# A change to a kernel

A Trainium2 kernel in raw Bass. Each change is traced through the code before it is run; then its result is given, and at the end why.

## The inputs

From the reference program:

~~~python
D_MODEL = 1024
BATCH = 1
SEQ = 128
DEPTH = 1
DEC_BATCH = 1
DEC_SEQ = 2048
PAST_LEN = 256
GRID_W = 64
MIX_WIDTH = D_MODEL
POOL_WINDOWS = (2, 4, 8, 16)
POOL_WIDTH = MIX_WIDTH // 4
POOL_GROUP = POOL_WIDTH // len(POOL_WINDOWS)
ATTN_WIDTH = MIX_WIDTH - POOL_WIDTH
N_HEADS = 6
HEAD_DIM = ATTN_WIDTH // (2 * N_HEADS)
V_DIM = 2 * HEAD_DIM
IN_WIDTH = POOL_WIDTH + 3 * ATTN_WIDTH
N_EXPERTS = 16
CAPACITY_FACTOR = 2
D_EXPERT = D_MODEL
ROPE_BASE = 10000.0
EPS = 1e-6
Q_BLOCK = 128
kernel_name = "hybrid_pool_diffattn_ec_moe_diffusion_step"
_drawn_inputs = setup_inputs
def setup_inputs(seed: int = 0) -> dict:
    key = jax.random.key(seed)
    ks = jax.random.split(key, 32)
    f32 = jnp.float32
    nrm = lambda k, shape, s: jax.random.normal(k, shape, f32) * s
    D = D_MODEL
    return {
        "x_prompt": nrm(ks[0], (BATCH, SEQ, D), 1.0),
        "x_sample": nrm(ks[1], (DEC_BATCH, DEC_SEQ, D), 1.0),
        "cache_k": nrm(ks[2], (DEC_BATCH, DEPTH, PAST_LEN, N_HEADS, 2, HEAD_DIM), 1.0),
        "cache_v": nrm(ks[3], (DEC_BATCH, DEPTH, PAST_LEN, N_HEADS, V_DIM), 1.0),
        "c": nrm(ks[4], (DEC_BATCH, D), 1.0),
        "c_ctx": nrm(ks[5], (D,), 1.0),
        "norm1_g": 1.0 + nrm(ks[6], (DEPTH, D), 0.02),
        "norm2_g": 1.0 + nrm(ks[7], (DEPTH, D), 0.02),
        "w_ada": nrm(ks[8], (DEPTH, D, 6 * D), 0.5 * D ** -0.5),
        "b_ada": nrm(ks[9], (DEPTH, 6 * D), 0.02),
        "w_in": nrm(ks[10], (DEPTH, D, IN_WIDTH), D ** -0.5),
        "q_norm_g": 1.0 + nrm(ks[11], (DEPTH, HEAD_DIM), 0.02),
        "k_norm_g": 1.0 + nrm(ks[12], (DEPTH, HEAD_DIM), 0.02),
        "lambda_q1": nrm(ks[13], (DEPTH, HEAD_DIM), 0.1),
        "lambda_k1": nrm(ks[14], (DEPTH, HEAD_DIM), 0.1),
        "lambda_q2": nrm(ks[15], (DEPTH, HEAD_DIM), 0.1),
        "lambda_k2": nrm(ks[16], (DEPTH, HEAD_DIM), 0.1),
        "subln_g": 1.0 + nrm(ks[17], (DEPTH, V_DIM), 0.02),
        "w_pool": nrm(ks[18], (DEPTH, len(POOL_WINDOWS), POOL_GROUP, POOL_GROUP), POOL_GROUP ** -0.5),
        "pool_scale": 1.0 + nrm(ks[19], (DEPTH, POOL_WIDTH), 0.1),
        "w_out": nrm(ks[20], (DEPTH, MIX_WIDTH, D), MIX_WIDTH ** -0.5),
        "w_router": nrm(ks[21], (DEPTH, D, N_EXPERTS), D ** -0.5),
        "w_gate": nrm(ks[22], (DEPTH, N_EXPERTS, D, D_EXPERT), D ** -0.5),
        "w_up": nrm(ks[23], (DEPTH, N_EXPERTS, D, D_EXPERT), D ** -0.5),
        "w_down": nrm(ks[24], (DEPTH, N_EXPERTS, D_EXPERT, D), D_EXPERT ** -0.5),
    }
def setup_inputs(seed=0):
    import zlib
    import numpy as np
    out = dict(_drawn_inputs(seed))
    spreads = {}
    factors = {'cache_k': 6.348,
     'cache_v': 5.296,
     'norm1_g': 2.875,
     'norm2_g': 8.0,
     'q_norm_g': 8.0,
     'k_norm_g': 3.16,
     'lambda_q1': 8.0,
     'lambda_k1': 8.0,
     'lambda_q2': 8.0,
     'lambda_k2': 8.0,
     'subln_g': 8.0,
     'pool_scale': 4.328}
    for name, (base, spread) in spreads.items():
        noise = np.random.default_rng([zlib.crc32(name.encode()), seed]).standard_normal(out[name].shape)
        drawn = base * np.exp(spread * noise) if base else spread * noise
        out[name] = __import__('jax').numpy.asarray(drawn.astype(out[name].dtype))
    for name, factor in factors.items():
        out[name] = (out[name] * factor).astype(out[name].dtype)
    return out
~~~

## The kernel

This version passes the check below. Parts that the changes do not touch are left out, as marked.

~~~python
from contextlib import ExitStack
import numpy as np
import concourse.bass as bass
from concourse import mybir
F32 = mybir.dt.float32
F32R = mybir.dt.float32r
BF16 = mybir.dt.bfloat16
U32 = mybir.dt.uint32
ALU = mybir.AluOpType
ACT = mybir.ActivationFunctionType
AX = mybir.AxisListType.X
P = 128
D = 1024
KD = D // P
T = 2048
TP = 128
NS = T // P
NT = NS + 1
PAST = 256
NPAST = PAST // P
H = 6
HD = 64
POOL = 256
WINDOWS = (2, 4, 8, 16)
KEYS = PAST + T
GRID_W = 64
EPS = 1e-6
LAMBDA_INIT = 0.2
NE = 16
CAP = 2 * T // NE
CAPP = 2 * TP // NE
# ... lines 32 to 43 stand in the diff
class Bag:
    pass
class Slot:
    def __init__(self, h, i, j=None, odd=0, first=None):
        self.h, self.j, self.odd, self.first = h, j, odd, first
        self.i = i if j is None else first + 2 * j + odd
        ref = i if j is None else first + odd
        self.par = parity(h, ref)
        self.prev_par = 1 - self.par if ref or h >= 2 else 0
        self.zero = j is None and i == 0
        self.front, self.back, self.qkv, self.kq = kinds(h, ref)
def parity(h, i):
    return (max(h, 1) - 1 + i) % 2
def kinds(h, i):
    front = None if h < 1 or h > H else ("prompt" if i == NS else "sample")
    if i:
        back = None if h < 1 or h > H else "sample"
    else:
        back = "prompt" if h >= 2 else None
    return front, back, h < H, (h < H if i else 1 <= h <= H)
def previous(s):
    if s.j is not None:
        return Slot(s.h, None, s.j, s.odd - 1, s.first)
    if s.i:
        return Slot(s.h, s.i - 1)
    return Slot(s.h - 1, NS) if s.h else None
def late(s):
    return s.h == H and not s.zero
def all_steps():
    return [(h, i) for h in range(H + 1) for i in range(NT)] + [(H + 1, 0)]
class Event:
    def __init__(self, sem, per, par=None, sync=None):
        self.sem, self.par, self.sync = sem, par, sync
        self.per, self.start, total = {}, {}, 0
        for step in all_steps():
            n = per(*step, *kinds(*step))
            if par is not None and parity(*step) != par:
                n = 0
            self.start[step], self.per[step] = total, n
            total += n
        self.total = total
    def before(self, s):
        if s.j is None:
            return self.start[(s.h, s.i)]
        base = self.start[(s.h, s.first + s.odd)]
        pair = self.per[(s.h, s.first)] + self.per[(s.h, s.first + 1)]
        return base + pair * s.j if pair else base
    def wait(self, eng, s, k=0):
        value = self.before(s) + k
        if isinstance(value, int):
            if value > 0:
                eng.wait_ge(self.sem, value)
        else:
            assert self.start[(s.h, s.first + s.odd)] + k > 0
            eng.wait_ge(self.sem, value)
            if self.sync and eng is self.sync[0]:
                eng.sem_inc(self.sync[1], 1)
PIECES_FROM, PIECES = 3, 12
PIECE = KD * 3 * P // PIECES
def run_steps(eng, h, body):
    first = PIECES_FROM + (2 if h <= 1 else 0)
    for i in range(first):
        body(Slot(h, i))
    with eng.Fori(0, (NS - 1 - first) // 2) as j:
        for odd in range(2):
            body(Slot(h, None, j, odd, first))
    for i in range(NS - 1, NT):
        body(Slot(h, i))
def stage_heads(nc, g, io, outs, held):
    GROUPS = ((0, 1024), (1024, KEYS))
    LAST_GROUPS = ((0, 1024), (1024, 2048), (2048, KEYS))
    BLOCKS = KEYS // P
    TGROUPS = [[0, 1]] + [list(range(b, b + 4)) for b in range(2, BLOCKS, 4)]
    ACT_COPIES = 4
    W3 = 3 * P
    sems = []
    with ExitStack() as ctx:
        def sb(name, shape, dt=F32):
            return ctx.enter_context(nc.sbuf_tensor(name, shape, dt))
        def lent(name, width):
            with nc.sbuf_tensor(name, [P, width], F32) as x:
                return x[:]
        def sem(name):
            sems.append(held.enter_context(nc.semaphore(name)))
            return sems[-1]
# ... lines 129 to 162 left out
        on = sb("on", [P, P])
# ... lines 164 to 222 left out
        ps_s = ctx.enter_context(nc.psum_tensor("ps_s", [P, 5 * 512], F32))
        ps_t = ctx.enter_context(nc.psum_tensor("ps_t", [P, 2, 512], F32))
        ps_m = ctx.enter_context(nc.psum_tensor("ps_m", [P, 512], F32))
# ... lines 226 to 280 left out
        spent, g.spent = g.spent, sems
        block = ctx.enter_context(nc.Block())
# ... lines 283 to 286 left out
        def pieces(s):
            return (s.j is not None or PIECES_FROM <= s.i < NS - 1) and 1 <= s.h < H - 1
# ... lines 289 to 307 left out
        @block.sync
        def _(sp):
# ... lines 310 to 312 left out
            def load_queries(t, prior):
                if t.front == "sample":
                    s_ready.wait(sp, prior, 0)
                    if t.j is None and t.i < 2:
# ... lines 317 to 428 left out
            def first_pass(s):
# ... lines 430 to 437 left out
                if p is not None and p.kq:
# ... lines 439 to 448 left out
            def load_half(t, prior):
                if prior is not None:
# ... lines 451 to 461 left out
            def body(s):
# ... lines 463 to 467 left out
                if s.j is not None:
# ... lines 469 to 473 left out
                if t.h == H and 1 < t.i < NS if t.j is None else t.h == H:
# ... lines 475 to 480 left out
                elif p.back:
                    save_out(p)
                if s.j is None and s.i < 3 and s.h + 1 < H:
# ... lines 484 to 496 left out
                if s.h == H - 1 and s.j is None and s.i == 2:
# ... lines 498 to 520 left out
        @block.tensor
        def _(pe):
            def scores(s, c):
# ... lines 524 to 535 left out
                for n, (lo, hi) in enumerate(groups_of(s)):
                    if c == 1 and s.front == "sample":
                        exp_done.wait(pe, s, n + 1)
                    elif s.front == "sample" and not s.zero:
# ... lines 540 to 549 left out
                    for first, last in parts_of:
# ... lines 551 to 554 left out
                        elif first > lo and c == 0 and s.back == "prompt":
# ... lines 556 to 564 left out
            def turn(s, n):
# ... lines 566 to 568 left out
                if s.j is None and s.i == 2 and n == 0 and s.h < H:
# ... lines 570 to 575 left out
                elif n >= 2:
# ... lines 577 to 582 left out
            def weighted(s, n):
# ... lines 584 to 589 left out
                if n == 0:
                    qk_copied.wait(pe, s)
                    v_copied.wait(pe, s)
                    mod2_done.wait(pe, s, 1 if late(s) and (s.j is not None or s.i < NS) else 0)
# ... lines 594 to 608 left out
            def project(s, ks):
                if ks[0] == 0:
# ... lines 611 to 619 left out
                    if free is not None:
# ... lines 621 to 719 left out
            def mix_pool(n):
# ... lines 721 to 725 left out
                elif n >= 6 and n % 2:
# ... lines 727 to 765 left out
            def late_body(s):
# ... lines 767 to 771 left out
                if s.j is not None or s.i < NS:
# ... lines 773 to 793 left out
            def body(s):
# ... lines 795 to 818 left out
                if not ahead and s.h == H and (s.j is not None or s.i < NS):
# ... lines 820 to 824 left out
                elif s.back:
# ... lines 826 to 828 left out
                if s.j is None and s.i == 1 and s.h < H:
# ... lines 830 to 845 left out
        @block.scalar
        def _(act):
            def copy_turned(s, n):
                aT_ready.wait(act, s, n + 1)
                if s.h == 1 and s.j is None and s.i == 1 and n == 0:
# ... lines 851 to 896 left out
            def copy_projected(s):
# ... lines 898 to 901 left out
                if s.j is None and s.i == NS:
# ... lines 903 to 943 left out
            def high_pooled(n):
# ... lines 945 to 949 left out
                elif n and not in_cat_b(n):
# ... lines 951 to 975 left out
            def late_body(s):
# ... lines 977 to 980 left out
                if s.j is not None or s.i < NS:
# ... lines 982 to 989 left out
            def body(s):
# ... lines 991 to 1010 left out
                if s.j is None and s.i == 1 and s.h < H:
# ... lines 1012 to 1016 left out
                if s.h == H - 1 and s.j is None and s.i == NS - 1:
# ... lines 1018 to 1023 left out
                if s.j is None and s.i == 1 and s.h < H:
# ... lines 1025 to 1046 left out
        @block.gpsimd
        def _(pool):
# ... lines 1049 to 1052 left out
            def rotate(s):
# ... lines 1054 to 1056 left out
                elif s.h == 1 and s.zero:
# ... lines 1058 to 1090 left out
            def body(s):
                if s.h == H - 1 and s.j is None and s.i == 2:
                    qkv_ready.wait(pool, s)
                    nc.gpsimd.memset(w_lent[:, 4096:6144], 0.0).then_inc(blk_zero, 1)
                if s.h == H - 1 and s.j is None and s.i == NS - 1:
# ... lines 1096 to 1125 left out
        @block.vector
        def _(dve):
# ... lines 1128 to 1343 left out
            def late_body(s):
# ... lines 1345 to 1371 left out
                if s.j is None and s.i == NS:
# ... lines 1373 to 1385 left out
            def body(s):
# ... lines 1387 to 1432 left out
                if s.j is None and s.i == 1 and s.h < H:
# ... lines 1434 to 1486 left out
def stage_output(nc, g, io, outs, held):
    LOOP_FROM, LOOP_PAIRS = 3, 6
    sems = []
    with ExitStack() as ctx:
        def sb(name, shape, dt=F32):
            return ctx.enter_context(nc.sbuf_tensor(name, shape, dt))
        def sem(name):
            sems.append(held.enter_context(nc.semaphore(name)))
            return sems[-1]
# ... lines 1496 to 1514 left out
        ps_y = ctx.enter_context(nc.psum_tensor("ps_y", [P, 2, 2, 512], F32))
        ps_t = ctx.enter_context(nc.psum_tensor("o_ps_t", [P, 2, 512], F32))
        ps_l = ctx.enter_context(nc.psum_tensor("ps_l", [P, 512], F32))
# ... lines 1518 to 1537 left out
        spent, g.spent = g.spent, sems
        block = ctx.enter_context(nc.Block())
        @block.sync
        def _(sp):
            def hold(sem_, value):
                wait_positive(sp, sem_, value)
                if not isinstance(value, int):
                    sp.sem_inc(passed, 1)
            def tile_of(t):
                return bass.ds(t, 1)
            def load(t, par, prompt, before):
                hold(y_ready, t - 1)
                sp.dma_start(cat[:, par].bitcast(F32).rearrange("p k l c -> p (k l c)"),
                             g.cat[tile_of(t)].rearrange("o p k l c -> (o p) (k l c)")).then_inc(cat_in[par], 16)
                hold(x1_done, t - 1)
                src = io["x_prompt"][0] if prompt else io["x_sample"][0].rearrange("(t p) d -> t p d", p=P)[
                    tile_of(t)].rearrange("o p d -> (o p) d")
                sp.dma_start(xt[:, par, :], src).then_inc(x_in[par], 16)
            def store(t, par, prompt, before):
                hold(x1_done, t + 1)
                dst = outs["y_prompt"][0] if prompt else outs["y_sample"][0].rearrange("(t p) d -> t p d", p=P)[
                    tile_of(t)].rearrange("o p d -> (o p) d")
                sp.dma_start(dst, x1[:, par, :]).then_inc(x1_saved[par], 16)
                hold(h2_done, t + 1)
                sp.dma_start(g.h2.rearrange("(t p) d -> t p d", p=P)[tile_of(t)].rearrange("o p d -> (o p) d"),
                             h2[:, par, :]).then_inc(h2_saved[par], 16)
            def body(t, par, prompt, before):
                if isinstance(t, int):
                    if t + 1 < NT:
                        load(t + 1, 1 - par, int(t + 1 == NS), (t + 1) // 2)
                else:
                    load(t + 1, 1 - par, 0, None)
                store(t, par, prompt, before)
            for k in range(KD):
                sp.dma_start(w_raw[:, k, :], io["w_out"][0, k * P:k * P + P, :]).then_inc(wraw_in[k], 16)
                if k == 0:
                    load(0, 0, 0, 0)
            for b in range(2):
                for n, at in enumerate((2, 3, 4)):
                    sp.dma_start(rows[:, b, n, :], g.mod[b, at * D:at * D + D].partition_broadcast(P)).then_inc(rows_in, 16)
            sp.dma_start(g2[:], io["norm2_g"][0].partition_broadcast(P)).then_inc(rows_in, 16)
            sp.dma_start(w_router[:], io["w_router"][0].rearrange("(k p) e -> p k e", p=P)).then_inc(router_in, 16)
            run_tiles(sp, body)
            for q in range(2):
                sp.wait_ge(x1_saved[q], 16 * ((NT + 1 - q) // 2))
                sp.wait_ge(h2_saved[q], 16 * ((NT + 1 - q) // 2))
        @block.tensor
        def _(pe):
            def turn(t, par):
                wait_positive(pe, h2_done, t + 1)
                wait_positive(pe, h2T_done, 2 * t)
                for half in range(2):
                    for k in range(4 * half, 4 * half + 4):
                        mm = nc.tensor.transpose(ps_t[:, half, (k % 4) * P:(k % 4) * P + P], h2[:, par, k * P:k * P + P],
                                                 g.ident[:])
                    mm.then_inc(h2T_ready, 1)
            def logits(t, par):
                if isinstance(t, int) and t == 0:
                    pe.wait_ge(router_in, 16)
                wait_positive(pe, h2T_done, 2 * t + 2)
                wait_positive(pe, lexp_done, t)
                wait_positive(pe, lmax_done, t)
                for k in range(KD):
                    mm = nc.tensor.matmul(ps_l[:, 0:NE], h2T[:, k, :], w_router[:, k, :], start=(k == 0),
                                          stop=(k == KD - 1))
                mm.then_inc(logits_ready, 1)
            def body(t, par, prompt, before):
                wait_positive(pe, cat_in[par], 16 * before + 16)
                wait_positive(pe, gated, 2 * t - 2)
                for k in range(KD):
                    if isinstance(t, int) and t == 0:
                        pe.wait_ge(whi, k + 1)
                        pe.wait_ge(wlo, k + 1)
                    for a, b in ((0, 0), (0, 1), (1, 0)):
                        for half in range(2):
                            mm = nc.tensor.matmul(ps_y[:, par, half, :], cat[:, par, k, a, :],
                                                  w[:, b, k, 512 * half:512 * half + 512],
                                                  start=(k == 0 and a + b == 0), stop=(k == KD - 1 and a == 1))
                    if k == 6 and not (isinstance(t, int) and t == 0):
                        turn(t - 1, 1 - par)
                mm.then_inc(y_ready, 1)
                if not (isinstance(t, int) and t == 0):
                    logits(t - 1, 1 - par)
            run_tiles(pe, body)
            turn(NT - 1, 0)
            logits(NT - 1, 0)
        @block.vector
        def _(dve):
# ... lines 1626 to 1669 left out
        @block.scalar
        def _(act):
            for k in range(KD):
                act.wait_ge(wraw_in[k], 16)
                nc.scalar.copy(w[:, 0, k, :], w_raw[:, k, :]).then_inc(whi, 1)
            def exponentials(t):
                wait_positive(act, nmax_done, t + 1)
                wait_positive(act, aff_done, t)
                nc.scalar.activation(lexp[:], ps_l[:, 0:NE], ACT.Exp, bias=nmax[:], accum_out=lsum[:]).then_inc(lexp_done, 1)
            def copies(t):
                wait_positive(act, logits_ready, t)
                for half in range(2):
                    wait_positive(act, h2T_ready, 2 * t + half + 1)
                    nc.scalar.copy(h2T[:, 4 * half:4 * half + 4, :],
                                   ps_t[:, half, :].rearrange("p (k c) -> p k c", c=P)).then_inc(h2T_done, 1)
            def body(t, par, prompt, before):
                if not (isinstance(t, int) and t == 0):
                    copies(t - 1)
                    exponentials(t - 1)
                wait_positive(act, x1_done, t + 1)
                wait_positive(act, ss_done, t)
                wait_positive(act, ms_done, t)
                nc.scalar.activation(junk[:], x1[:, par, :], ACT.Square, accum_out=ss[:, par:par + 1]).then_inc(ss_done, 1)
            run_tiles(act, body)
            copies(NT - 1)
            exponentials(NT - 1)
        @block.gpsimd
        def _(pool):
            def body(t, par, prompt, before):
                wait_positive(pool, ms_done, t + 1)
                wait_positive(pool, scaled, t - 1)
                nc.gpsimd.tensor_tensor(rinv[:, par:par + 1], ms[:, par:par + 1], g.nhalf[:, 0:1],
                                        ALU.pow).then_inc(rinv_done, 1)
            clear_spent(pool, spent)
            run_tiles(pool, body)
def stage_select(nc, g, held):
    ROUNDS, STEPS = 10, 8
    sems = []
    with ExitStack() as ctx:
        def sb(name, shape, dt=F32):
            return ctx.enter_context(nc.sbuf_tensor(name, shape, dt))
        def sem(name):
            sems.append(held.enter_context(nc.semaphore(name)))
            return sems[-1]
# ... lines 1714 to 1735 left out
        ps_c = ctx.enter_context(nc.psum_tensor("ps_c", [P, 512], F32))
        ps_r = ctx.enter_context(nc.psum_tensor("ps_r", [P, NS, NE], F32))
        pad_r = ctx.enter_context(nc.psum_tensor("pad_r", [P, 256], F32))
        ps_rp = ctx.enter_context(nc.psum_tensor("ps_rp", [P, 512], F32))
        ps_w = ctx.enter_context(nc.psum_tensor("ps_w", [P, 4, 512], F32))
# ... lines 1741 to 1745 left out
        spent, g.spent = g.spent, sems
        block = ctx.enter_context(nc.Block())
        def over_tiles(x, n):
            return x.rearrange("p (o e) -> p o e", o=1).broadcast_to([P, n, NE])
        @block.gpsimd
        def _(pool):
            nc.gpsimd.iota(lane[:], [[1, P]], base=P, channel_multiplier=-1).then_inc(made_lanes, 1)
            nc.gpsimd.iota(offset[:, 0:1], [[0, 1]], base=0, channel_multiplier=1).then_inc(made_lanes, 1)
            for n, value in enumerate((1.0, float(RATIO))):
                nc.gpsimd.memset(ones[:, n, :], value).then_inc(set_up, 1)
            pool.wait_ge(set_up, 2)
            for n in range(2):
                nc.gpsimd.affine_select(out=tri[:, n, :], in_=ones[:, n, :], compare_op=ALU.is_gt, fill=0.0, base=0,
                                        pattern=[[1, P]], channel_multiplier=-1).then_inc(tri_made, 1)
            nc.gpsimd.iota(g.slots[:], [[1, CAP]], base=1, channel_multiplier=0,
                           allow_small_or_imprecise_dtypes=True).then_inc(iotas, 1)
            nc.gpsimd.iota(g.vals[:, :, :, 0], [[0, NT], [0, NE]], base=0, channel_multiplier=1,
                           allow_small_or_imprecise_dtypes=True).then_inc(iotas, 1)
            nc.gpsimd.iota(g.vals[:, :, :, 1], [[1, NT], [0, NE]], base=0, channel_multiplier=0,
                           allow_small_or_imprecise_dtypes=True).then_inc(iotas, 1)
            nc.gpsimd.memset(g.tile_off[:], 0.0).then_inc(iotas, 1)
            pool.wait_ge(iotas, 4)
            nc.gpsimd.memset(g.tile_off[:, 0:1], float(T)).then_inc(iotas, 1)
            clear_spent(pool, spent)
        @block.vector
        def _(dve):
# ... lines 1772 to 1853 left out
        @block.scalar
        def _(act):
            for n in (0, 2, 4):
                act.wait_ge(turned, n + 1)
                src = ps_w[:, n, :] if n < 4 else ps_rp[:, 0:P]
                nc.scalar.copy(affT[:, 512 * n:min(512 * n + 512, NT * P)], src).then_inc(turned_s, 1)
        @block.tensor
        def _(pe):
            wide_done, masks_done, sel_done = g.sel_steps
            def count():
                for t in range(NS):
                    nc.tensor.matmul(ps_c[:, 0:NE], ones[:, 0, :], mask[:, t, :], start=(t == 0), stop=(t == NS - 1))
                return nc.tensor.matmul(ps_c[:, NE:2 * NE], ones[:, 1, :], mask[:, NS, :], start=True, stop=True)
            def turn(n):
                pe.wait_ge(spread, n // 2 + 1 if n < 4 else 2)
                for t in range(4 * n, min(4 * n + 4, NT)):
                    at = (t % 4) * P
                    mm = nc.tensor.transpose(ps_w[:, n, at:at + P] if n < 4 else ps_rp[:, 0:P],
                                             wide[:, t].rearrange("p k e -> p (k e)"), g.ident[:])
                mm.then_inc(turned, 1)
            def rank(m, unit):
                nc.tensor.matmul(ps_r[:], tri[:, 0, :], m[:, 0:NS, :], start=True, stop=False, skip_group_check=True)
                for t in range(NS - 1):
                    later = m[:, t:t + 1, :].broadcast_to([P, NS - 1 - t, NE])
                    nc.tensor.matmul(ps_r[:, t + 1:NS, :], ones[:, 0, :], later, start=False, stop=(t == NS - 2),
                                     skip_group_check=True)
                return nc.tensor.matmul(ps_rp[:, 0:NE], tri[:, unit, :], m[:, NS, :], start=True, stop=True)
            for n in range(5):
                turn(n)
            pe.wait_ge(set_up, 2)
            for r in range(ROUNDS):
                pe.wait_ge(tried, r + 1)
                nc.tensor.matmul(ps_c[:, 0:2], same[:], ind[:], start=True, stop=True).then_inc(judged, 1)
            pe.wait_ge(step, wide_done)
            for n in range(2):
                mm = nc.tensor.transpose(ps_c[:, P * n + P:P * n + 2 * P], wide[:, n].rearrange("p k e -> p (k e)"), g.ident[:])
            mm.then_inc(th_ready, 1)
            pe.wait_ge(step, masks_done)
            count().then_inc(counted, 1)
            pe.wait_ge(tri_made, 2)
            rank(equal, 1).then_inc(ranks, 1)
            pe.wait_ge(step, sel_done)
            rank(sel, 0).then_inc(ranks, 1)
def stage_experts(nc, g, io, outs):
    SLABS = 12
    RAW, RING = 4, 3
    TILES = ((0, P), (CAPP, P), (CAPP + P, P))
    sems = []
    with ExitStack() as ctx:
        def sb(name, shape, dt=F32):
            return ctx.enter_context(nc.sbuf_tensor(name, shape, dt))
        def sem(name):
            sems.append(ctx.enter_context(nc.semaphore(name)))
            return sems[-1]
        raw = sb("e_raw", [P, RAW, 2048])
        w = sb("e_w", [P, RING, 2, 2048], F32R)
        hot = sb("hot", [P, NS, CAP], BF16)
        hot_p = sb("hot_p", [P, CAPP], BF16)
        vcur = sb("vcur", [P, NT, 5], BF16)
        found = sb("found", [P, 3, 5])
        gsum = sb("gsum", [P, 3])
        g_next = sb("g_next", [P, 3])
        g_cur = sb("g_cur", [P, 3])
        i_next = sb("i_next", [P, 3], U32)
        i_cur = sb("i_cur", [P, 3], U32)
        xg = sb("xg", [P, 2, D])
        h2p = sb("h2_prompt", [P, D])
        hot_all = sb("hot_all", [P, NE, CAPP])
        xTp = sb("xT_prompt", [P, NE, 2, KD, CAPP], F32R)
        xT = sb("xT", [P, 2, KD, SLOTS], F32R)
        sg_ = sb("silu_g", [P, 2, SLOTS])
        h32 = sb("e_h32", [P, 2, SLOTS])
        hid = sb("hid", [P, 2, KD, SLOTS], F32R)
        yT = sb("e_yT", [P, 2, 2, SLOTS])
        y = sb("e_y", [P, 3, D])
        gate2 = sb("gate2", [P, 2, D])
        ps_gu = ctx.enter_context(nc.psum_tensor("ps_gu", [P, 4, 512], F32))
        ps_d = ctx.enter_context(nc.psum_tensor("ps_d", [P, 3, 512], F32))
        ps_x = ctx.enter_context(nc.psum_tensor("ps_x", [P, 512], F32))
        raw_in = [sem(f"raw_in{q}") for q in range(RAW)]
        w_hi, w_lo, slab_done = sem("e_whi"), sem("e_wlo"), sem("slab_done")
        gate2_in = sem("gate2_in")
        moved, hot_done, listed, found_done, idx_done, gs1, gs2 = (
            sem(n) for n in ("e_moved", "hot_done", "listed", "found_done", "idx_done", "gs1", "gs2"))
        gathered, xT_ready, xT_hi, xT_lo = sem("gathered"), sem("exT_ready"), sem("exT_hi"), sem("exT_lo")
        h2p_in, hot_all_done, xT_placed = sem("h2p_in"), sem("hot_all_done"), sem("exT_placed")
        xTp_ready, xTp_hi, xTp_lo = sem("xTp_ready"), sem("xTp_hi"), sem("xTp_lo")
        silu_done, h32_done, hid_hi, hid_lo = (sem(n) for n in ("silu_done", "eh32_done", "hid_hi", "hid_lo"))
        yT_ready, yT_copied, yT_turned = sem("yT_ready"), sem("yT_copied"), sem("yT_turned")
        y_done, added = sem("y_done"), sem("added")
        passed, found_set = sem("e_passed"), sem("found_set")
        PAIRS = KD // 2
        def turned_at(e, p):
            bank = ps_gu[:, p, :] if isinstance(e, int) and e == 0 else ps_x[:]
            return bank.rearrange("p (k c) -> p k c", k=2)
        def picked_at(p):
            bank = ps_d[:, p, :] if p < 3 else ps_x[:]
            return bank.rearrange("p (k e c) -> p k e c", k=2, e=NE)
        def run_experts(eng, body):
            body(0, False, True)
            with eng.Fori(0, NE - 2) as j:
                body(j + 1, True, True)
# ... lines 1956 to 1962 stand in the diff
            sp.dma_start(h2p[:], g.h2[NS * P:NT * P, :]).then_inc(h2p_in, 16)
            sp.dma_start(gate2[:, 0, :], g.mod[0, 5 * D:6 * D].partition_broadcast(P)).then_inc(gate2_in, 16)
            sp.dma_start(gate2[:, 1, :], g.mod[1, 5 * D:6 * D].partition_broadcast(P)).then_inc(gate2_in, 16)
            def body(e, before, more):
                for s in range(SLABS):
                    n = SLABS * e + s
                    wait_positive(sp, w_lo, n - RAW + 1)
                    if not isinstance(e, int):
                        sp.sem_inc(passed, 1)
                    name, q = ("w_down", s - 8) if s >= 8 else ("w_gate" if s % 2 == 0 else "w_up", s // 2)
                    src = io[name][0].rearrange("e (k p) n -> e p k n", p=P)
                    src = src[bass.ds(e, 1), :, :, 256 * q:256 * q + 256]
                    dst = raw[:, s % RAW, :].rearrange("p (k n) -> p k n", n=256)
                    sp.dma_start(dst, src.rearrange("o p k n -> (o p) k n")).then_inc(raw_in[s % RAW], 16)
            run_experts(sp, body)
        @block.gpsimd
        def _(pool):
            def hold(sem_, value):
                wait_positive(pool, sem_, value)
                if not isinstance(value, int):
                    pool.sem_inc(passed, 1)
            def gather(e):
                hold(idx_done, e + 1)
                hold(xT_ready, PAIRS * e)
                for n in range(2):
# ... lines 1988 to 1998 stand in the diff
                                                 y[0:rows, n, :], None, compute_op=ALU.add).then_inc(added, 16)
# ... lines 2000 to 2010 stand in the diff
                wait_positive(pe, hot_done, 3 * e + 3)
                wait_positive(pe, xT_lo, PAIRS * e)
                for half in range(2):
                    for t in range(NS):
                        nc.tensor.matmul(ps_x[:, 5 + 5 * half:10 + 5 * half], hot[:, t, half * P:half * P + P],
                                         vcur[:, t, :], start=(t == 0), stop=(t == NS - 1))
                nc.tensor.matmul(ps_x[0:CAPP, 0:5], hot_p[:], vcur[:, NS, :], start=True, stop=True).then_inc(listed, 1)
            def pick(p):
                if p == 0:
                    pe.wait_ge(h2p_in, 16)
                    pe.wait_ge(hot_all_done, 1)
                if p == 3:
                    pe.wait_ge(found_done, 2)
                for m in range(2):
                    at = (2 * p + m) * P
                    mm = nc.tensor.matmul(picked_at(p)[:, m], h2p[:, at:at + P], hot_all[:], start=True, stop=True)
                mm.then_inc(xTp_ready, 1)
            def turn(e, p):
                if p == 0:
                    wait_positive(pe, gathered, 32 * e + 32)
                    wait_positive(pe, found_done, 2 * e + 2)
                bank = turned_at(e, p)
                wait_positive(pe, xT_lo, 0 if isinstance(e, int) and e == 0 else PAIRS * e + p)
                for m in range(2):
                    at = (2 * p + m) * P
                    for n in range(2):
                        mm = nc.tensor.transpose(bank[:, m, n * P:n * P + P], xg[:, n, at:at + P], g.ident[:])
                mm.then_inc(xT_ready, 1)
            def turn_back(e, d):
                wait_positive(pe, yT_copied, 8 * e + 2 * d + 2)
                if d % 2 == 0:
                    wait_positive(pe, y_done, 6 * e + 3 * (d // 2))
                for f in range(2):
                    at = ((2 * d + f) % 4) * P
                    for m, (c0, wd) in enumerate(TILES):
                        mm = nc.tensor.transpose(ps_d[:, m, at:at + P], yT[:, d % 2, f, c0:c0 + wd], g.ident[:])
                mm.then_inc(yT_turned, 1)
            def body(e, before, more):
                for s in range(8):
                    wait_positive(pe, w_lo, SLABS * e + s + 1)
                    q = s // 2
                    if s == 0:
                        wait_positive(pe, xT_lo, PAIRS * e + PAIRS)
                        wait_positive(pe, xT_placed, e + 1)
                    if s < 2:
                        wait_positive(pe, yT_copied, 8 * e - 2 + 2 * s if before else 0)
                    wait_positive(pe, (silu_done, h32_done)[s % 2], 4 * e + q)
                    for f in range(2):
                        for k in range(KD):
                            for a, b in ((0, 0), (0, 1), (1, 0)):
                                mm = nc.tensor.matmul(ps_gu[:, 2 * (s % 2) + f, 0:SLOTS],
                                                      w_view(s, a)[:, k, f * P:f * P + P], xT[:, b, k, :],
                                                      start=(k == 0 and a + b == 0), stop=(k == KD - 1 and a == 1))
                    mm.then_inc(slab_done, 1)
                    if s == 0 and before:
                        turn_back(e - 1, 3)
                    if s == 4 and more:
                        make_list(e + 1)
                for s in range(8, SLABS):
                    d = s - 8
                    wait_positive(pe, w_lo, SLABS * e + s + 1)
                    if d < 2:
                        wait_positive(pe, (silu_done, h32_done)[d], 4 * e + 4)
                    else:
                        wait_positive(pe, yT_copied, 8 * e + 2 * d - 2)
                    def down(f, ks):
                        for k in ks:
                            for a, b in ((0, 0), (0, 1), (1, 0)):
                                mm = nc.tensor.matmul(ps_gu[:, 2 * (d % 2) + f, 0:SLOTS],
                                                      w_view(s, a)[:, k, f * P:f * P + P], hid[:, b, k, :],
                                                      start=(k == 0 and a + b == 0), stop=(k == KD - 1 and a == 1))
                        if ks[-1] == KD - 1:
                            mm.then_inc(yT_ready, 1)
                    if d == 0:
                        wait_positive(pe, hid_lo, 4 * e + 3)
                        down(0, range(6))
                        down(1, range(6))
                        wait_positive(pe, hid_lo, 4 * e + 4)
                        rest = range(6, KD)
                    else:
                        rest = range(KD)
# ... lines 2092 to 2099 stand in the diff
            make_list(0)
            for p in range(PAIRS):
                pick(p)
            for p in range(PAIRS):
                turn(0, p)
            pe.wait_ge(xTp_lo, PAIRS)
            run_experts(pe, body)
        def wait_read(eng, e, s):
            if s < 0:
                e, s = e - 1, s + SLABS
            if s >= 8:
                wait_positive(eng, yT_ready, 8 * e + 2 * (s - 8) + 2)
            else:
                wait_positive(eng, slab_done, 8 * e + s + 1)
        @block.scalar
        def _(act):
            def split(e, s, more):
                if s >= SLABS:
                    if not more:
                        return
                    e, s = e + 1, s - SLABS
                wait_positive(act, raw_in[s % RAW], 16 * (3 * e + s // RAW + 1))
                if not (isinstance(e, int) and e == 0 and s < RING):
                    wait_read(act, e, s - RING)
                nc.scalar.copy(w[:, s % RING, 0, :], raw[:, s % RAW, :]).then_inc(w_hi, 1)
            def picked(p):
                act.wait_ge(xTp_ready, p + 1)
                nc.scalar.copy(xTp[:, :, 0, 2 * p:2 * p + 2, :].rearrange("p e k c -> p k e c"), picked_at(p)
                               ).then_inc(xTp_hi, 1)
            def place_prompt(e):
                if isinstance(e, int) and e == 0:
                    act.wait_ge(xTp_lo, PAIRS)
                wait_positive(act, slab_done, 8 * e)
                src = xTp[:, bass.ds(e, 1)].rearrange("p o a k c -> p (o a) k c")
                nc.scalar.copy(xT[:, :, :, 0:CAPP], src).then_inc(xT_placed, 1)
            def turned(e, p):
                wait_positive(act, xT_ready, PAIRS * e + p + 1)
                nc.scalar.copy(xT[:, 0, 2 * p:2 * p + 2, CAPP:], turned_at(e, p)).then_inc(xT_hi, 1)
            def body(e, before, more):
                for s in range(SLABS):
                    split(e, s + 2, more)
                    if s < 8:
                        q = s // 2
                        if s % 2 == 0:
                            wait_positive(act, slab_done, 8 * e + s + 1)
                            wait_positive(act, h32_done, 4 * e + q)
                            nc.scalar.activation(sg_[:], ps_gu[:, 0:2, 0:SLOTS], ACT.Silu).then_inc(silu_done, 1)
                        else:
                            wait_positive(act, h32_done, 4 * e + q + 1)
                            nc.scalar.copy(hid[:, 0, 2 * q:2 * q + 2, :], h32[:]).then_inc(hid_hi, 1)
                    else:
                        d = s - 8
                        wait_positive(act, yT_turned, 4 * e + d - 1)
                        for f in range(2):
                            wait_positive(act, yT_ready, 8 * e + 2 * d + f + 1)
                            nc.scalar.copy(yT[:, d % 2, f, :], ps_gu[:, 2 * (d % 2) + f, 0:SLOTS]).then_inc(yT_copied, 1)
                            if more and f == 0:
                                turned(e + 1, d)
                        if more and d == 0:
                            place_prompt(e + 1)
            for p in range(PAIRS):
                picked(p)
            for s in range(2):
                split(0, s, True)
            place_prompt(0)
            for p in range(PAIRS):
                turned(0, p)
            run_experts(act, body)
        @block.vector
        def _(dve):
            def one_hot(e):
                wait_positive(dve, listed, e)
                at = g.place[:, :, bass.ds(e, 1)]
                nc.vector.tensor_tensor(hot[:], g.slots[:].rearrange("p (o c) -> p o c", o=1).broadcast_to([P, NS, CAP]),
                                        at[:, 0:NS].broadcast_to([P, NS, CAP]), ALU.is_equal).then_inc(hot_done, 1)
                nc.vector.tensor_tensor(hot_p[:], g.slots[:, 0:CAPP],
                                        at[:, NS].broadcast_to([P, CAPP]), ALU.is_equal).then_inc(hot_done, 1)
                nc.vector.tensor_copy(vcur[:], g.vals[:, :, bass.ds(e, 1), :].rearrange("p t o c -> p t (o c)")
                                      ).then_inc(hot_done, 1)
            def read_list(e):
# ... lines 2180 to 2184 left out
                wait_positive(dve, gathered, 32 * e)
# ... lines 2186 to 2191 left out
            def move_list(e):
                wait_positive(dve, added, 48 * e)
# ... lines 2194 to 2197 left out
            def split(e, s, more):
                if s >= SLABS:
                    if not more:
# ... lines 2201 to 2217 left out
            def result(e, half):
                wait_positive(dve, yT_turned, 4 * e + 2 * half + 2)
                wait_positive(dve, moved, 2 * e + 2)
                for m in range(3):
                    rows = CAPP if m == 0 else P
                    sl = slice(512 * half, 512 * half + 512)
                    nc.vector.scalar_tensor_tensor(y[0:rows, m, sl], ps_d[0:rows, m, :], g_cur[0:rows, m:m + 1],
                                                   gate2[0:rows, int(m == 0), sl], ALU.mult, ALU.mult).then_inc(y_done, 1)
            def body(e, before, more):
                for s in range(SLABS):
                    split(e, s + 2, more)
                    if s == 1 and before:
                        result(e - 1, 1)
                    if s == 2 and more:
                        one_hot(e + 1)
                    if s == 5:
                        move_list(e)
                        if more:
# ... lines 2236 to 2245 left out
                    if s >= 8 and more:
                        turned(e + 1, s - 8)
                if not more:
# ... lines 2249 to 2264 left out
def build(nc, io, outs, stop=None):
# ... lines 2266 to 2271 left out
    with ExitStack() as ctx:
        def sb(name, shape, dt=F32):
            return ctx.enter_context(nc.sbuf_tensor(name, shape, dt))
        g.ident = sb("ident", [P, P])
        g.nhalf = sb("nhalf", [P, 4])
        g.consts = ctx.enter_context(nc.semaphore("consts"))
# ... lines 2278 to 2321 left out
def kernel(**inputs):
# ... lines 2323 to 2332 left out
    return tuple(r.results[0][name] for name, _ in _OUTS)
~~~

## The check

Each version is built for the chip and then run in the instruction-level simulator with its race detector on. The run must end, and the outputs must be finite and agree with the reference within bounds. A version can fail by a data race, a semaphore race, a deadlock, NaN or inf, wrong values, a read of memory that it has not written, or a refusal by the build. The simulator fills memory that was never written with NaN and refuses most reads of bytes that still belong to an earlier tile.

## Change 1, to the kernel above

~~~diff
--- before.py
+++ after.py
@@ -32,12 +32,6 @@
 SLOTS = CAPP + CAP
 PAD = 8
 MODS = 6 * D
-def clear_semaphores(nc, sems):
-    with nc.Block() as block:
-        @block.gpsimd
-        def _(pool):
-            for s in sems:
-                pool.sem_clear(s)
 def clear_spent(pool, sems):
     for s in sems:
         pool.sem_clear(s)
@@ -1956,7 +1950,6 @@
             body(NE - 1, True, False)
         def w_view(s, part):
             return w[:, s % RING, part, :].rearrange("p (k n) -> p k n", n=256)
-        ctx.callback(clear_semaphores, nc, sems)
         block = ctx.enter_context(nc.Block())
         @block.sync
         def _(sp):
@@ -1988,11 +1981,14 @@
                     nc.gpsimd.indirect_dma_start(xg[:, n, :], None, g.h2,
                                                  bass.IndirectOffsetOnAxis(i_next[:, n + 1:n + 2], 0)
                                                  ).then_inc(gathered, 16)
-            def scatter(e):
-                hold(y_done, 6 * e + 6)
+            def scatter(e, more):
+                if more:
+                    hold(y_done, 6 * e + 6)
                 hold(moved, 2 * e + 2)
                 hold(added, 48 * e)
                 for n in range(3):
+                    if not more:
+                        hold(y_done, 6 * e + 4 + n)
                     rows = CAPP if n == 0 else P
                     dst = outs["y_prompt"][0] if n == 0 else outs["y_sample"][0]
                     nc.gpsimd.indirect_dma_start(dst, bass.IndirectOffsetOnAxis(i_cur[0:rows, n:n + 1], 0),
@@ -2000,11 +1996,16 @@
             def body(e, before, more):
                 if more:
                     gather(e + 1)
-                scatter(e)
+                scatter(e, more)
             gather(0)
             clear_spent(pool, g.spent)
             run_experts(pool, body)
+            for x in sems:
+                if x is not added:
+                    pool.sem_clear(x)
+            pool.drain()
             pool.wait_ge(added, 48 * NE)
+            pool.sem_clear(added)
         @block.tensor
         def _(pe):
             def make_list(e):
@@ -2092,8 +2093,10 @@
                     down(0, rest)
                     if more:
                         turn(e + 1, d)
+                    elif d == 3:
+                        turn_back(e, 2)
                     down(1, rest)
-                    if d:
+                    if d and (more or d < 3):
                         turn_back(e, d - 1)
                 if not more:
                     turn_back(e, 3)
~~~

### Trace

1. Hunks in order.
- `clear_semaphores` is deleted. It was a separate block in which Pool cleared semaphores.
- `ctx.callback(clear_semaphores, nc, sems)` is deleted, so the clearing after the experts block is gone.
- `scatter(e, more)`: the last expert waits `y_done` at `6e+4+n` per DMA instead of once at `6e+6`. It touches `y`, `i_cur`, `added`, `y_done`.
- Pool tail: clears every entry of `sems` except `added`, drains, waits `added >= 48*NE`, clears `added`.
- PE, last expert, d = 3: `turn_back(e, 2)` moves between `down(0)` and `down(1)`. It touches `yT`, `ps_d`, `yT_turned`.

2. Is the deleted name used elsewhere? The printed use is the removed callback. Lines 2278 to 2321 of `build` are left out, so another use cannot be excluded or assumed. `g.spent` is handled by `clear_spent`, which stays.

3. PE order with NE = 16, e = 15. For d = 0, `d and ...` is false, so there is no turn back. For d = 1, `down(0)`, `down(1)`, `turn_back(15,0)`. For d = 2, `turn_back(15,1)`. For d = 3, `down(0)`, `turn_back(15,2)`, `down(1)`, and the second condition is false because `more` is False and d is 3. Then `if not more: turn_back(e, 3)`. Each d is turned once, in order, and `yT_turned` ends at 64. For e = 0 and for the loop body, `more` is true, the `elif` is not taken and `d and (more or d < 3)` reduces to `d`, so they are unchanged.

4. Can PE block inside d = 3? `turn_back(15,2)` waits `yT_copied` at 8*15+4+2 = 126. ACT supplies 125 and 126 with the d = 2 copies, which need `yT_ready` 125 and 126, from `down(0)` and `down(1)` of d = 2, and `yT_turned` at 60+2-1 = 61. That is `turn_back(15,0)`, issued at d = 1. All precede d = 3 on PE.

5. It also waits `y_done` at 90+3 = 93, from `result(15,0)`. That needs `yT_turned` at 62, given by `turn_back(15,1)` at the end of d = 2, and `moved` at 32, given by `move_list(15)` at s = 5. The line that places `result(e, 0)` in the vector body is among 2236 to 2245, left out. Could VectorE need `down(1)` of d = 3 before it? The printed VectorE work for s >= 8 is `split(e, s + 2, more)`, which in its printed part tests `if not more` once s+2 reaches 12, and `turned` only with `more`. `yT_copied` is counted as two per d by ACT alone. No printed wait gives such a cycle.

6. ACT at d = 3 waits `yT_turned` at 60+3-1 = 62, not 63, so it does not need the moved transpose. It copies f = 0 after `yT_ready` 127 into `yT[:, 1, 0]`, while `turn_back(15,2)` reads `yT[:, 0]`. These are different bytes. Copy f = 1 follows `yT_ready` 128, and `turn_back(15,3)` waits `yT_copied` 128. No cycle.

7. PSUM. At d = 3, `down(0)` uses `ps_gu` bank 2 and is complete, with `stop` at k = 7, before the transposes write `ps_d` banks 0 to 2, columns 0 to 255. `down(1)` then opens bank 3. Does a read meet the transposes? `result(15,0)` reads columns 0 to 511-wide banks `ps_d[0:rows, m, :]`, and 93 closes only after its third instruction, so reads are finished. ACT reads bank 2 during PE writes to `ps_d` and bank 3, different banks. `turn_back(15,3)` writes `ps_d` columns 256 to 511. `result(15,1)` waits `yT_turned` 64. The Trainium skill's PSUM page says an fp32 transpose acts on the written-bits, but nothing accumulates in `ps_d` here.

8. A correction to step 7: the width of `result`. The printed code reads the whole 512-wide bank `ps_d[0:rows, m, :]` for a half, so half 0 uses d = 0 (columns 0 to 255) and d = 1 (columns 256 to 511). Half 1 uses d = 2 and 3. The overwrite of half 0 is therefore guarded by 93, as found. The conclusion stands.

9. Partial scatter. After half 0, `y_done` is 93. Half 1 adds 94 after m = 0, 95 after m = 1, 96 after m = 2, by `for m in range(3)`. Scatter n = 0 waits 94 and reads `y[0:16, 0, :]`, whose both halves are written by then. n = 1 waits 95, n = 2 waits 96. All increments come from VectorE, a strict FIFO engine by the skill, and ride on the producing instruction. `result(14,1)` runs at s = 1 and contributes up to 90, so a count of 94 cannot be met by a different mix. `i_cur` is guarded by `moved` 32, still before the loop. `hold(added, 720)` stays. The left-out lines after `if not more:` could order the writes of half 1 differently, but the printed `result` is the only `y_done` source.

10. Earlier experts: `more` true, `hold(y_done, 6*e + 6)` remains. In the `Fori`, `hold` also raises `passed`, as before. The last e is an int, so no `passed` increments arise there.

11. Clears. Pool reaches them after `y_done` >= 96. Is every other engine past its last wait and increment?
- VectorE: 96 comes from its last result instruction; waits on `silu_done`, `hid_hi`, `w_hi`, `listed`, `added` (720) lie before it.
- PE: that result waited `yT_turned` 64, carried by PE's final transpose.
- ACT: PE waited `yT_copied` 128, carried by ACT's last copy; the last expert's `split` returns for s+2 >= 12.
- SP: its final DMA raises `raw_in[3]` to 16*48, which ACT waits through `16 * (3 * e + s // RAW + 1)`. SP's `passed` increments are earlier in its program than those DMAs.
Those four chains end at Pool's wait for 96.

12. Can an increment land after a clear? `gathered` reaches 512, and PE's `turn(15, 0)` waits 32*15+32 = 512. `idx_done` 16 is waited by `gather(15)`. `h2p_in` is waited in `pick`. `xTp_lo`, `hid_lo`, `xT_lo`, `w_lo`, `h32_done`, `xT_placed` finals are waited by PE. `moved` 32 is waited by Pool. `gate2_in` must be waited by VectorE in left-out lines. The three last scatters are still in flight but increment only `added`, the one excluded. `added` is cleared after `wait_ge(added, 768)`, where 768 = 16 experts * 3 * 16, the full count, which the DMA page requires.

13. Could Pool clear a semaphore before its own wait is met? `hold` issues its waits on the same Pool stream, ahead of the clears; clears and waits are sequencer work in order. No Pool compute instruction in this stage increments anything, so the place of `pool.drain()` after the clears leaves nothing behind. `g.spent` was cleared after `gather(0)` and is disjoint from the local `sems`.

14. Weighing. No fault found. The riskiest new access is the clearing of live semaphores inside the block; it is closed by `hold(y_done, 6 * e + 4 + n)` at n = 2 (96), which transitively follows `yT_turned` 64, `yT_copied` 128 and all `raw_in`. The remaining doubt is in left-out lines: a further use of `clear_semaphores`, or VectorE work after its last `y_done`. The forecast is a pass.

Verdict before the run: it passes the check (chance of passing: 83 in 100).

### Result

The version failed with a semaphore race.

~~~text
SemaphoreRace: Pool (I-18725) drains, which waits for semaphore $186  to reach 512, the software DGE's count for the DMAs it queued on it, but the semaphore is at 0 after being decremented or cleared by Pool (I-18705) without a dma_reset: on hardware Pool is still waiting (dma_reset the semaphore before clearing it).
~~~

## Trying a fix

The message says that Pool's drain I-18725 waits for $186 to reach 512, the count of software-generated DMAs, while Pool's own I-18705 has cleared it. That semaphore is `gathered`: two indirect loads per expert, 16 each, over 16 experts give 512. It is the sixteenth entry of `sems`; 19 more clears follow when `added` is skipped, so the next instruction, I-18725, is exactly the new `pool.drain()`. The loads had landed, but the added loop `if x is not added` erased their count before the drain looked for it. Step 13 overlooked this. The repair must keep every semaphore of Pool's DMAs intact until the drain. Only `gathered` and `added` are such; clearing `gathered` beside `added` leaves the other clears overlapping the last scatters.

~~~diff
--- before.py
+++ after.py
@@ -2002,9 +2002,10 @@
             run_experts(pool, body)
             for x in sems:
-                if x is not added:
+                if x is not added and x is not gathered:
                     pool.sem_clear(x)
             pool.drain()
             pool.wait_ge(added, 48 * NE)
             pool.sem_clear(added)
+            pool.sem_clear(gathered)
         @block.tensor
         def _(pe):
~~~

The drain now finds `gathered` at 512 and waits until `added` reaches 768; both are cleared only afterwards, and each is still cleared once. No wait or increment on `gathered` remains by then, since PE's last `turn` waited for 512. The main risk is a later drain, likely at the block's end, that still expects the old counts. The earlier version also cleared both after its experts block and passed, which makes that risk moderate to small. Chance of passing: 80 in 100.

The patched version passed the check.

The run confirms the order: with `gathered` kept until after `pool.drain()`, the check passes; on a chip the patched version was not run. The patch cures the fault. It gives up only the early clear of `gathered`, which now follows `wait_ge(added, 48 * NE)`; the other clears still overlap the last scatters. The later drain "likely at the block's end" was a guess beyond the printed lines, and the run stopped at none. The word "must" in the try is too strict: the message names another repair, a `dma_reset` of the semaphore before its clear, which was not run.

## Why change 1 failed

The rule comes from the message: a Pool drain waits for each semaphore to reach the count that the software DGE holds for it, and a clear without `dma_reset` leaves that count standing. Before the change no explicit drain stood in this tail, and the callback, registered before the block was entered, cleared only after its exit. By the message, Pool on a chip would still be waiting, a hang (not run).

The trace in hindsight. Step 13 went wrong: "No Pool compute instruction in this stage increments anything, so the place of `pool.drain()` after the clears leaves nothing behind." Only compute was considered, not Pool's indirect DMAs in `gather` and `scatter`. What a Pool drain waits for was assumed, not checked.

Step 12 had the right number, 512, but asked only whether an increment could land after the clear. It never asked whether a later Pool instruction still depended on the value. Step 14 repeated the miss: it called the clearing closed by the wait for 96 and left doubt only in the left-out lines, while the deciding lines were printed.

Step 12's list was also incomplete: `found_set`, `gs1` and `gs2` were, among others, cleared and not visited. The patched version clears them at the same place and passed. The wait and bank counts of steps 4 to 9 recount correctly, with step 7's loose halves already corrected in step 8.

To carry over. Where semaphores are cleared after software-DGE DMAs, list the Pool-queued DMA semaphores and check that no Pool drain follows a clear of any of them without a `dma_reset`, unless an earlier drain has already met their counts and no further Pool DMA is queued on them. That last exception is inferred from the patched version's pass: no drain after its clears of `gathered` and `added` is printed. Proving that all increments have landed is not enough.
